# Two-layer trunk with attention, gating, convolution mixing and squared-ReLU feed-forward

A Trainium2 kernel in Tile, and a series of changes to it. Each change is traced through the code, then its result is given.

Weights stream as units of 1024 elements per partition by sync-queue DMA into `wpool`; Scalar copies each into a high F32R part and Vector subtracts to form the low part, both held in `hpool` or, at times, in an extra pool. PE multiplies high and low parts of activations and weights, and sums the products in PSUM tiles, mostly of `pacc`. Evacuation, norms, attention lanes and gating are Python generators which `step` issues between matmuls, paced by estimated engine clocks. Single-buffer PSUM tiles are guarded by the locks `sc`, `tr` and `o`, while semaphores and slot releases are generated from the tile accesses. Each sublayer ends in `sublayer_end`, which normalises `yt`, adds it to `X` and, except at the very end, prepares the next `xhl`.

## The inputs

The reference program's inputs, by name, type and shape:

~~~text
x: float32 [1, 256, 2048]
g_mix_pre: float32 [2, 2048]
g_mix_post: float32 [2, 2048]
w_in: float32 [2, 2048, 5120]
gmlp_w: float32 [2, 8, 128, 128]
gmlp_b: float32 [2, 8, 128]
diff_lam: float32 [2, 4, 64]
diff_subln: float32 [2, 128]
conv_w: float32 [2, 31, 512]
conv_b: float32 [2, 512]
conv_norm: float32 [2, 512]
w_out: float32 [2, 2048, 2048]
g_ffn_pre: float32 [2, 2048]
g_ffn_post: float32 [2, 2048]
w_ff1: float32 [2, 2048, 8192]
w_ff2: float32 [2, 8192, 2048]
~~~

## The kernel

This version passes the check below. Parts that the changes do not touch are left out, as marked.

~~~python
import math
from contextlib import ExitStack
import numpy as np
import concourse.bass as bass
import concourse.tile as tile
from concourse import mybir
from concourse.masks import make_identity
from concourse._compat import with_exitstack
F32 = mybir.dt.float32
F32R = mybir.dt.float32r
BF16 = mybir.dt.bfloat16
AF = mybir.ActivationFunctionType
ALU = mybir.AluOpType
AX = mybir.AxisListType
PSUM = bass.MemoryType.PSUM
P = 128
L = 2
D = 2048
T = 256
GW = 512
FF = 8192
KD = D // P
EPS = 1e-6
TAPS = 31
PAD = TAPS - 1
HALF = 8
N_HEADS_ALL = 12
MASKED = 3.0e38
W_BUFS, H_BUFS, X_BUFS = 3, 6, 2
LAG = 1.5
D_ = 0.13
EARLY = 0.13
HELD = 1
CALM_LAG = 1.0
TURNS = ((0, 0), (0, 1), (0, 2), (1, 0), (1, 1), (1, 2), (0, 3), (1, 3))
SLOPES = 2.0 ** (-8.0 * np.arange(1, N_HEADS_ALL + 1) / N_HEADS_ALL)
DIFF_SLOPES = [float(SLOPES[j]) for j in range(0, N_HEADS_ALL, 3)]
DIL_SLOPES = [float(SLOPES[j]) for j in range(N_HEADS_ALL) if j % 3 != 0]
SCALE = 64 ** -0.5
SLOPE_PAIRS = [(s, s) for s in DIFF_SLOPES] + [tuple(DIL_SLOPES[2 * i : 2 * i + 2]) for i in range(4)]
LAM_INIT = [0.8 - 0.6 * float(np.exp(-0.3 * li)) for li in range(L)]
A_U, A_V, B_Q, B_K, B_V, C_Q, C_K, C_V, D_A, D_G = range(10)
IN_ORDER = []
# ... lines 44 to 55 left out
OUT_GROUPS = (2, 1, 3, 0)
PG_MIX_PRE, PG_FFN_PRE = 0, 16
P_CONV_B, P_CONV_N, P_SUBLN, P_CONV_W = 32, 36, 40, 41
NPAR = P_CONV_W + 4 * TAPS
class Paced:
    written = {}
    def __init__(self, engine, cost, lead=None):
        self.engine, self.cost, self.lead, self.t, self.table = engine, cost, lead, 0.0, None
# ... lines 64 to 79 left out
    def known(self, x):
        n = x.tensor.name
        t, e = self.written.get((n, x.offset // 512)) or self.written.get(n, (0.0, None))
        if e is self:
            t = self.written.get((n, x.offset, 0), (0.0, None))[0] if self.lead else 0.0
        return t + 0.13
def _free(ap):
    return int(np.prod(ap.shape[1:]))
def _pe_cost(name, a):
    return _free(a[0]) * (4 if name == "matmul" and a[1].dtype == F32 else 1) / 2400 + 0.003
def _dve_cost(name, a):
    n = _free(a[1] if name in ("reduce_max", "reduce_sum", "bn_stats") else a[0])
    return ((128 if name == "scalar_tensor_tensor" else 70) + n) / 960
def _act_cost(name, a):
    return (140 + _free(a[0])) / 1200
def _dma_cost(name, a):
    return int(np.prod(a[0].shape)) * 4 / 354e3
@with_exitstack
def trunk_kernel(ctx, tc, xT, xt, wu, par, gpost, gw, gb, lam, ndist, mult, out):
    nc = tc.nc
    ctx.enter_context(tc.manual_schedule())
    const = ctx.enter_context(tc.tile_pool(name="const", bufs=1))
    big = ctx.enter_context(tc.tile_pool(name="big", bufs=1))
    wpool = ctx.enter_context(tc.tile_pool(name="wpool", bufs=W_BUFS))
    hpool = ctx.enter_context(tc.tile_pool(name="hpool", bufs=H_BUFS))
    ev = ctx.enter_context(tc.tile_pool(name="ev", bufs=2))
    st = ctx.enter_context(tc.tile_pool(name="st", bufs=1))
    tiny = ctx.enter_context(tc.tile_pool(name="tiny", bufs=2))
    pacc = ctx.enter_context(tc.tile_pool(name="pacc", bufs=4, space=PSUM))
    psc = ctx.enter_context(tc.tile_pool(name="psc", bufs=1, space=PSUM))
    ptr = ctx.enter_context(tc.tile_pool(name="ptr", bufs=1, space=PSUM))
    po = ctx.enter_context(tc.tile_pool(name="po", bufs=1, space=PSUM))
    tiny.tile([P, 8], F32, tag="even", name="even", bufs=1)
    Paced.written = {}
    G, PE = nc.gpsimd, Paced(nc.tensor, _pe_cost)
    V, S = Paced(nc.vector, _dve_cost, PE), Paced(nc.scalar, _act_cost, PE)
    Q = Paced(nc.sync, _dma_cost, V)
    prm = const.tile([P, L, NPAR], F32, name="prm")
    nc.scalar.dma_start(prm[:, 0, 0:KD], par[:, 0, 0:KD])
    X = big.tile([P, 2, D], F32, name="X")
    ones = const.tile([P, P], F32, name="ones")
    G.memset(ones, 1.0)
    warm = po.tile([P, P], F32, tag="o", name="warm")
    for _ in range(8):
        nc.tensor.matmul(warm, ones, ones, start=True, stop=True)
    epst = const.tile([P, 1], F32, name="epst")
    G.memset(epst, EPS)
    S.activation(tiny.tile([P, 1], F32, tag="pre", name="pre"), epst, AF.Copy)
    nc.gpsimd.dma_start(prm[:, 0, KD:], par[:, 0, KD:])
    nc.gpsimd.dma_start(prm[:, 1, :], par[:, 1, :])
    ndist_sb = const.tile([P, 3 * P], BF16, name="ndist_sb")
    mult_sb = const.tile([P, 3 * P], F32, name="mult_sb")
    ident = const.tile([P, P], F32, name="ident")
    make_identity(nc, ident)
    identb = const.tile([P, P], BF16, name="identb")
    G.tensor_copy(identb, ident)
    nsl = const.tile([P, 8, 2, 2], F32, name="nsl")
    qsc = const.tile([P, 8], F32, name="qsc")
# ... lines 138 to 142 left out
    lamv = const.tile([P, L], F32, name="lamv")
    subg = const.tile([P, L], F32, name="subg")
    bt = const.tile([P, L, 8], F32, name="bt")
    def par_ap(li, c):
        return prm[:, li, c : c + 1]
    def prepare(room):
# ... lines 149 to 151 left out
        ndist_f = ev.tile([P, GW], F32, tag="junk", name="ndist_f", bufs=1)[:, 0 : 3 * P]
# ... lines 153 to 158 left out
        ls = tiny.tile([P, L, 2], F32, tag="ls", name="ls", bufs=1)
        V.reduce_sum(ls, lp, axis=AX.X)
        yield S, V.t + D_
        le = tiny.tile([P, L, 2], F32, tag="le", name="le", bufs=1)
# ... lines 163 to 171 left out
    def load_one(parts=None):
        u = state["dma"]
        if u not in wt:
            wt[u] = wpool.tile([P, HALF * P], F32, tag="w", name=f"w{u}")
        c = slice(0, HALF * P) if parts is None else halves[parts]
        Q.dma_start(wt[u][:, c], wu[u][:, c])
        state["dma"] += parts != 0
    halves = [slice(j * HALF * P // 2, (j + 1) * HALF * P // 2) for j in range(2)]
    def split_part(j):
        u = state["hi"]
        if j == 0:
            wh[u], wl[u] = [hpool.tile([P, HALF * P], F32R, tag=x, name=f"{x}{u}") for x in "hl"]
# ... lines 184 to 195 left out
    def split_hi():
        u = state["hi"]
        pool = room_for(u)
        h = pool.tile([P, HALF * P], F32R, tag="h", name=f"h{u}")
        l = pool.tile([P, HALF * P], F32R, tag="l", name=f"l{u}")
        pool_of[u] = pool
        S.activation(h, wt[u], AF.Copy)
        wh[u], wl[u], hi_at[u] = h, l, S.t
        state["hi"] += 1
    def split_lo():
        u = state["lo"]
        t = wt.pop(u)
        V.tensor_tensor(wl[u], t, wh[u].bitcast(F32), ALU.subtract)
        state["lo"] += 1
        if state["dma"] < n_units:
            load_one()
    def room_for(u):
        used = list(pool_of.values())
        if used.count(hpool) < H_BUFS:
            return hpool
        extra = state["extra"]
        return extra if extra and u < state["extra_to"] and used.count(extra) < X_BUFS else None
    def use(u, low=True):
        state["cur"] = max(state["cur"], u)
        while state["hi"] <= u:
            split_hi()
        if not low:
            return
        while state["lo"] <= u:
            if state["hi"] <= state["lo"]:
                split_hi()
            split_lo()
    def done(u):
        wh.pop(u)
        wl.pop(u)
        pool_of.pop(u)
    unit = [0]
    soon, front, queue, lanes, back = [], [], [], [None, None], []
    held = [0]
    locks, freed = set(), {}
    def take(name):
        while name in locks:
            yield None, lambda: name not in locks
        locks.add(name)
        yield PE, freed.get(name, 0.0) + D_
    def give(name):
        locks.discard(name)
        freed[name] = max(V.t, S.t)
    def behind(engine):
        return engine.t - PE.t < (CALM_LAG if state["end"] else LAG)
    def may(e, now):
        engine, t = e[1:3]
        if engine is None:
            return t()
        if now is not None:
            return t <= now
        return t <= PE.t if engine is PE else t <= max(PE.t, engine.t) and behind(engine)
    def run(e):
        try:
            e[1:3] = next(e[0])
        except StopIteration:
            return False
        return True
    def entry(g):
        return [g, None, lambda: True]
    def split_next(most, now):
        lo, hi = state["lo"], state["hi"]
        if lo < hi and lo - state["cur"] <= most and not state["held"] and (now is not None or hi_at[lo] <= max(PE.t, V.t) and behind(V)):
            split_lo()
            return True
        if (hi < n_units and hi - lo < (W_BUFS if state["end"] else 2) and hi - state["cur"] <= most and room_for(hi)
                and (now is not None or S.known(wt[hi]) <= max(PE.t, S.t) and behind(S))):
            split_hi()
            return True
        return False
    def any_of(lst, now):
        for e in lst:
            if e is not None and may(e, now):
                if not run(e):
                    for x in (soon, front, back):
                        if e in x:
                            x.remove(e)
                    if e in lanes:
                        lanes[lanes.index(e)] = None
                return True
        return False
    def step(now=None):
        for j in range(2):
            if lanes[j] is None and queue:
                lanes[j] = entry(queue.pop(0)(j))
        if split_next(1, now) or any_of(soon[:2], now) or any_of(front, now) or split_next(2, now):
            return True
        if state["calm"]:
            return state["end"] and split_next(H_BUFS + X_BUFS, now)
        return any_of(lanes, now) or any_of(back[:1], now) or split_next(H_BUFS + X_BUFS, now)
    def pump():
        while step():
            pass
    def force(cond):
        now = PE.t
        while not cond():
            if not step() and not step(now):
                now += 0.2
    def later(f, n=1):
        held[0] += n
        def g():
            yield S, t
            yield from f()
            held[0] -= n
        t = PE.t + 0.2
        soon.append(entry(g()))
    def idle():
        return not (soon or front or queue or back or any(ln is not None for ln in lanes))
    def mm_c(ps, u, k, rhs, kk, t=None, parts="hl"):
        w = slice(k * P, (k + 1) * P)
        if t is None and "h" in parts:
            PE.matmul(ps, wh[u][:, w], rhs[:, kk, :], start=kk == 0, stop=False)
        elif t is not None:
            both = lambda x: x.rearrange("p (s t) -> p s t", s=2)[:, :, t * P : (t + 1) * P]
            PE.matmul(both(ps), wh[u][:, w], both(rhs[:, kk, :]), start=kk == 0 and t == 0, stop=False)
        if t != 0 and "l" in parts:
            PE.matmul(ps[:, T:], wl[u][:, w], rhs[:, kk, 0:T], start=False, stop=kk == KD - 1)
    def mm_t(ps, u, w, xhl, kk, t):
        h = xhl[:, kk, t * P : (t + 1) * P]
        l = xhl[:, kk, T + t * P : T + (t + 1) * P]
        PE.matmul(ps, h, wh[u][:, w], start=kk == 0, stop=False)
        PE.matmul(ps, h, wl[u][:, w], start=False, stop=False)
        PE.matmul(ps, l, wh[u][:, w], start=False, stop=kk == KD - 1)
    def unit_c(rhs):
        force(lambda: held[0] < 4)
        ps = pacc.tile([P, 2 * T], F32, tag="acc", name=f"acc{unit[0]}")
        units = range(unit[0], unit[0] + 2)
        unit[0] += 2
        for part in "hl":
            for half, u in enumerate(units):
                use(u, part == "l")
                for k in range(HALF):
                    if k % 2 == 0:
                        pump()
                    mm_c(ps, u, k, rhs, half * HALF + k, parts=part)
                if part == "l":
                    done(u)
        return ps
    def unit_t(xhl, have=None):
        force(lambda: held[0] < 3)
        pss = [pacc.tile([P, GW], F32, tag="acc", name=f"acct{unit[0]}_{t}") for t in range(2)]
        for e in range(8):
            u = unit[0]
            unit[0] += 1
            use(u)
            for k in range(2):
                if have is not None:
                    force(lambda: 2 * e + k in have)
                for t in range(2):
                    pump()
                    mm_t(pss[t], u, slice(k * GW, (k + 1) * GW), xhl, 2 * e + k, t)
            done(u)
        return pss
    def units_t(xhl, n, after):
        c = HALF * P // n
        units = range(unit[0], unit[0] + KD // c)
        unit[0] += KD // c
        for t in range(2):
            force(lambda: held[0] < 4)
            ps = pacc.tile([P, n], F32, tag="acc", name=f"accu{units[0]}_{t}")
            for kk in range(KD):
                u, k = units[kk // c], kk % c
                use(u)
                pump()
                mm_t(ps, u, slice(k * n, (k + 1) * n), xhl, kk, t)
                if t == 1 and k == c - 1:
                    done(u)
            later(lambda ps=ps, t=t: after(ps, t))
    def group_c(rhs, have, order, us):
        force(lambda: held[0] < 2 and "sc" not in locks)
        locks.add("sc")
        pss = [pacc.tile([P, 2 * T], F32, tag="acc", name=f"accg{unit[0]}_{j}") for j in range(3)]
        pss.insert(0, psc.tile([P, 2, GW], F32, tag="sc", name=f"accg{unit[0]}_3")[:, 0, :])
        u0 = unit[0]
        unit[0] += 8
        def summed(j):
            u = ev.tile([P, T], F32, tag="us", name="us", bufs=4)
            yield from evac(pss[j], u)
            us.append(u)
            if j == 0:
                give("sc")
        for q, t in order:
            force(lambda: min(have[t : t + 1] if t is not None else have) > q)
            if t != 0:
                state["held"] = state["held"] and q < HELD
            use(u0 + 2 * q + 1, t != 0)
            for i in range(16):
                j, k = (i // 4, i % 4) if q == 3 or u0 == 0 else (i % 4, i // 4)
                if i % 2 == 0:
                    pump()
                args = lambda k: (pss[j], u0 + 2 * q + j // 2, (j % 2) * 4 + k, rhs, 4 * q + k, t)
                if t is None:
                    mm_c(*args(k), parts="h")
                    for n in range(4 if k == 3 else 0):
                        mm_c(*args(n), parts="l")
                else:
                    mm_c(*args(k))
                if q == 3 and k == 3:
                    later(lambda j=j: summed(j), 1 if j > 0 else 0)
            if t != 0:
                done(u0 + 2 * q)
                done(u0 + 2 * q + 1)
    def evac(ps, u):
        r = ev.tile([P, T], F32, tag="evr", name="evr", bufs=2)
        S.activation(r, ps[:, T:], AF.Copy)
        yield V, S.t + D_
        V.tensor_tensor(u, ps[:, 0:T], r, ALU.add)
        yield V, V.t
    def rsqrt(ss, n, shape, tag):
        a = tiny.tile(shape, F32, tag=tag + "a", name=tag + "a")
        V.tensor_scalar(a, ss, 1.0 / n, EPS, ALU.mult, ALU.add)
        yield S, V.t
        s = tiny.tile(shape, F32, tag=tag + "s", name=tag + "s")
        S.activation(s, ss, AF.Sqrt, bias=epst, scale=1.0 / n)
        yield V, S.t + D_
        r0 = tiny.tile(shape, F32, tag=tag + "r", name=tag + "r0")
        V.reciprocal(r0, s)
        yield V, V.t
        V.tensor_tensor(a, a, r0, ALU.mult)
        yield V, V.t
        V.scalar_tensor_tensor(a, a, -0.5, r0, ALU.mult, ALU.mult)
        yield V, V.t
        r = tiny.tile(shape, F32, tag=tag, name=tag)
        V.scalar_tensor_tensor(r, a, 1.5, r0, ALU.add, ALU.mult)
        return r
    def spread(r, tag):
        yield S, V.t + D_
        dg = ev.tile([P, 2, P], F32, tag="dg", name="dg", bufs=1)
# ... lines 429 to 432 left out
        ps = psc.tile([P, 2, GW], F32, tag="sc", name="spread")[:, 0, 0:T]
# ... lines 434 to 436 left out
        rb = st.tile([P, T], F32, tag=tag, name=tag)
        S.activation(rb, ps, AF.Copy)
        give("sc")
        return rb
    def hi_lo(dst, kk, src, scale=1.0):
        h = dst[:, kk, 0:T]
        S.activation(h, src, AF.Copy, scale=scale)
        yield V, S.t + D_
        if isinstance(scale, float):
            V.tensor_tensor(dst[:, kk, T:], src, h.bitcast(F32), ALU.subtract)
        else:
            V.scalar_tensor_tensor(dst[:, kk, T:], src, scale, h.bitcast(F32), ALU.mult, ALU.subtract)
    def x_square(t, q, sx):
        yield S, 0.0
        junk = ev.tile([P, GW], F32, tag="junk", name="junk", bufs=1)
        S.activation(junk, X[:, t, q * GW : (q + 1) * GW], AF.Square, accum_out=sx[:, t, q : q + 1])
    def x_stats(got, sx=None):
        if sx is None:
            ss = st.tile([P, T], F32, tag="ss", name="ssx")
            for k in range(KD):
                yield S, 0.0
                sq = ss if k == 0 else ev.tile([P, T], F32, tag="sq", name="sq")
# ... lines 459 to 468 left out
        else:
            yield V, S.t + D_
            s2 = tiny.tile([P, 2], F32, tag="s2", name="s2")
# ... lines 472 to 475 left out
    def token_sums(ss):
        ps = po.tile([P, 2], F32, tag="o", name="sums")
        for t in range(2):
            PE.matmul(ps[:, t : t + 1], ss[:, t * P : (t + 1) * P], ones[:, 0:1], start=True, stop=True)
        return ps
    def x_first(xhl, have):
        for k in range(4, KD):
            yield from hi_lo(xhl, k, x_in[:, k, :], par_ap(0, PG_MIX_PRE + k))
            have[0] = have[1] = (k + 1) // 4
            yield S, 0.0
    def y_rms(t, sy, beside):
        yield V, S.t + D_
        ss, a, s, r0, r = [tiny.tile([P, 1], F32, tag=f"y{j}", name=f"y{j}") for j in range(5)]
        V.reduce_sum(ss, sy[:, t, :], axis=AX.X)
        S.activation(s, ss, AF.Sqrt, bias=epst, scale=1.0 / D)
        V.tensor_scalar(a, ss, -0.5 / D, -0.5 * EPS, ALU.mult, ALU.add)
        beside()
        V.reciprocal(r0, s)
        V.scalar_tensor_tensor(a, a, r0, r0, ALU.mult, ALU.mult)
        V.scalar_tensor_tensor(r, a, 1.5, r0, ALU.add, ALU.mult)
        return r
    def turn(t, r, sx, xhl, li, gcol, have):
        yield None, lambda: True
        if t == 0:
            state["turned"] = 0
        for q in range(4):
            n = TURNS.index((t, q))
            place = sum(e[3] < n for e in front if len(e) > 3)
            front.insert(place, entry(turn_part(t, q, n, r, sx, xhl, li, gcol, have)) + [n])
    def turn_part(t, q, n, r, sx, xhl, li, gcol, have):
# ... lines 506 to 513 left out
        ps = pool.tile([P, 4, P], F32, tag=name, name="turned")
# ... lines 515 to 520 left out
        for k in range(4 * q, 4 * q + 4):
            V.scalar_tensor_tensor(
                xhl[:, k, T + t * P : T + (t + 1) * P], ps[:, k % 4, :], par_ap(li, gcol + k),
                xhl[:, k, t * P : (t + 1) * P].bitcast(F32), ALU.mult, ALU.subtract)
        give(name)
        have[t] = q + 1
        front.append(entry(x_square(t, q, sx)))
    def finish(t, r):
        yield V, 0.0
        for n in range(4):
            c = slice(GW * n, GW * (n + 1))
            V.scalar_tensor_tensor(X[:, t, c], yt[:, t, c], r, X[:, t, c], ALU.mult, ALU.add)
            Q.dma_start(out[:, t, c], X[:, t, c])
    def y_block(ps, t, c, n, add, sy):
        y = yt[:, t, c]
        if add:
            yield V, 0.0
            V.tensor_tensor(y, ps, y, ALU.add)
            ps = y
            yield S, V.t + D_
        if sy is not None:
            junk = ev.tile([P, GW], F32, tag="junk", name="junk", bufs=1)
            S.activation(junk[:, 0 : c.stop - c.start], ps, AF.Square, accum_out=sy[:, t, n : n + 1])
            if n == 4:
                return ps
            yield V, 0.0
            V.tensor_tensor(y, ps, gpb[:, c], ALU.mult)
        elif not add:
            S.activation(y, ps, AF.Copy)
    def sublayer_end(rhs, first, add, li, gcol, n0=0):
        nonlocal xhl
        sy = tiny.tile([P, 2, 5], F32, tag="sy", name="sy", bufs=1)
        sx = tiny.tile([P, 2, 4], F32, tag="sx", name="sx", bufs=1)
        have, us = [0, 0], []
        pss = first
        for n in range(3):
            if pss is None:
                pss = unit_t(rhs)
            for t in range(2):
                later(lambda ps=pss[t], t=t, n=n: y_block(ps, t, slice(GW * n, GW * (n + 1)), n, add, sy))
            pss = None
        def last_in(ps, t, n):
            c = slice(T * (n + 3), T * (n + 4))
            y = yield from y_block(ps, t, c, n, add, sy)
            if n == 4:
                state["calm"] = state["held"] = state["end"] = li is not None
                r = yield from y_rms(t, sy, lambda: V.tensor_tensor(yt[:, t, c], y, gpb[:, c], ALU.mult))
                g = finish(t, r) if li is None else turn(t, r, sx, xhl, li, gcol, have)
                front.insert(0, entry(g))
        if li is not None:
            xhl = big.tile([P, KD, 2 * T], F32R, tag="xhl", name="xhl")
        units_t(rhs, T, lambda ps, t: last_in(ps, t, 3))
        sqrt_soon()
        units_t(rhs, T, lambda ps, t: last_in(ps, t, 4))
        if li is None:
            force(idle)
            return None, None
        state["calm"] = True
        group_c(xhl, have, ((0, 0), (1, 0), (2, 0), (0, 1), (1, 1), (2, 1), (3, None)), us)
        state["calm"] = state["end"] = False
        return us, sx
    def sqrt_soon():
        t = tiny.tile([P, 1], F32, tag="pre", name="pre")
        S.activation(t, epst, AF.Sqrt)
    def conv_in(a, g):
        yield S, V.t + D_
        S.activation(g, g, AF.Sigmoid)
        yield V, S.t + D_
        h = mx.tile([P, PAD + T], F32, tag="ch", name="ch", bufs=4)
        G.memset(h[:, 0:PAD], 0.0)
        V.tensor_tensor(h[:, PAD:], a, g, ALU.mult)
        return h
    def conv_gen(li, parts, mhl, ready):
        acc = mx.tile([P, 4, T], F32, tag="cacc", name="cacc", bufs=1)
# ... lines 595 to 605 left out
        ss = st.tile([P, T], F32, tag="ss", name="css")
        S.activation(ss, acc[:, 0, :], AF.Square)
        for i in range(1, 4):
            sq = ev.tile([P, T], F32, tag="sq", name="sq")
# ... lines 610 to 631 left out
    COL = (slice(0, P), slice(P, 3 * P))
    def scores(pr, q, k, s2, nm):
        yield PE, V.t + D_
        yield from take("sc")
        ps = psc.tile([P, 2, GW], F32, tag="sc", name="sc")
        for j in range(2):
            PE.matmul(ps[:, j, 0 : 3 * P], identb, ndist_sb, start=True, stop=False)
        for b in range(2):
            for j in range(2):
                r = slice(64 * j, 64 * j + 64)
                PE.matmul(ps[:, j, COL[b]], q[r, b * P : (b + 1) * P], k[r, 0 : (b + 1) * P], start=False, stop=b == 1)
        scored.append(1)
        yield V, PE.t + D_
        m = tiny.tile([P, 2, 2], F32, tag=nm + "m", name="m", bufs=1)
# ... lines 646 to 648 left out
        yield V, V.t
        V.tensor_tensor(m, m, nsl[:, pr], ALU.mult)
        yield S, V.t + D_
        l = tiny.tile([P, 2, 2], F32, tag=nm + "l", name="l", bufs=1)
        for j in range(2):
            for b in range(2):
                S.activation(s2[:, j, COL[b]], ps[:, j, COL[b]], AF.Exp, bias=m[:, j, b : b + 1], scale=SLOPE_PAIRS[pr][j], accum_out=l[:, j, b : b + 1])
            yield S, 0.0
        give("sc")
        yield V, S.t + D_
        return l
    def transposed(p, nm):
        yield from take("tr")
        ps = ptr.tile([P, 3, P], F32, tag="tr", name="tr")
        for b in range(3):
            PE.transpose(ps[:, b, :], p[:, b * P : (b + 1) * P], ident)
        yield S, PE.t + D_
        pt = mx.tile([P, 3, P], F32, tag=nm + "pt", name="pt", bufs=1)
        S.activation(pt, ps, AF.Copy)
        give("tr")
        yield PE, S.t + D_
        return pt
    def values(o, c0, pt, v, w):
        PE.matmul(o[:, 0, c0], pt[:, 0, :], v[:, 0, w], start=True, stop=True)
        PE.matmul(o[:, 1, c0], pt[:, 1, :], v[:, 0, w], start=True, stop=False)
        PE.matmul(o[:, 1, c0], pt[:, 2, :], v[:, 1, w], start=False, stop=True)
    def turned(on, mhl, kk, scale, ready):
        yield PE, S.t + D_
        yield from take("tr")
        ps = ptr.tile([P, T], F32, tag="tr", name="trd")
        for b in range(2):
            PE.transpose(ps[:, b * P : (b + 1) * P], on[:, b, :], ident)
        yield S, PE.t + D_
        yield from hi_lo(mhl, kk, ps, scale)
        give("tr")
        ready.add(kk)
    def dil_gen(lane, li, pr, q, k, v, mhl, ready):
        nm = f"n{lane}"
        p = mx.tile([P, 2, 3 * P], F32, tag=nm + "s2", name="p2", bufs=1)
        yield from scores(4 + pr, q, k, p, nm)
        l = tiny.tile([P, 2, 2], F32, tag=nm + "l2", name="l2", bufs=1)
        for j in range(2):
            for b in range(2):
                V.scalar_tensor_tensor(p[:, j, COL[b]], p[:, j, COL[b]], 1.0, mult_sb[:, COL[b]], ALU.mult, ALU.mult, accum_out=l[:, j, b : b + 1])
                yield V, 0.0
        V.reciprocal(l, l)
        yield PE, V.t + D_
        pt = yield from transposed(p[:, 0], nm)
        yield from take("o")
        o = po.tile([P, 2, P], F32, tag="o", name="od")
        values(o, slice(0, 64), pt, v, slice(128 * pr, 128 * pr + 64))
        pt = yield from transposed(p[:, 1], nm)
        values(o, slice(64, 128), pt, v, slice(128 * pr + 64, 128 * pr + 128))
        yield S, PE.t + D_
        on = mx.tile([P, 2, P], F32, tag=nm + "on", name="on", bufs=1)
        for b in range(2):
            for j in range(2):
                S.activation(on[:, b, 64 * j : 64 * j + 64], o[:, b, 64 * j : 64 * j + 64], AF.Copy, scale=l[:, j, b : b + 1])
        give("o")
        yield from turned(on, mhl, pr, 1.0, ready)
    def diff_gen(lane, li, h, q, k, v, mhl, ready):
        nm = f"n{lane}"
        p = mx.tile([P, 2, 3 * P], F32, tag=nm + "s2", name="p2", bufs=1)
        l = yield from scores(h, q, k, p, nm)
        V.reciprocal(l, l)
        yield V, V.t
        V.tensor_scalar(l[:, 1], l[:, 1], lamv[:, li : li + 1], None, ALU.mult)
        yield S, V.t + D_
        for b in range(2):
            S.activation(p[:, 1, COL[b]], p[:, 1, COL[b]], AF.Copy, scale=l[:, 1, b : b + 1])
        for b in range(2):
            yield V, S.t + D_ if b == 0 else 0.0
            V.scalar_tensor_tensor(p[:, 0, COL[b]], p[:, 0, COL[b]], l[:, 0, b : b + 1], p[:, 1, COL[b]], ALU.mult, ALU.subtract)
        yield PE, V.t + D_
        pt = yield from transposed(p[:, 0], nm)
        yield from take("o")
        o = po.tile([P, 2, P], F32, tag="o", name="ob")
        values(o, slice(0, P), pt, v, slice(h * P, (h + 1) * P))
        yield S, PE.t + D_
        ss = tiny.tile([P, 2], F32, tag=nm + "oss", name="oss", bufs=1)
        on = mx.tile([P, 2, P], F32, tag=nm + "on", name="onb", bufs=1)
        for b in range(2):
            S.activation(on[:, b, :], o[:, b, :], AF.Square, accum_out=ss[:, b : b + 1])
        yield V, S.t + D_
        rs = yield from rsqrt(ss, P, [P, 2], nm + "ors")
        yield S, V.t + D_
        for b in range(2):
            S.activation(on[:, b, :], o[:, b, :], AF.Copy, scale=rs[:, b : b + 1])
        give("o")
        yield from turned(on, mhl, 4 + h, subg[:, li : li + 1], ready)
    def gate_gen(lane, li, vn, wT, done_z):
        for c in range(2):
            yield V, S.t + D_
            s6 = tiny.tile([P, 6], F32, tag="s6", name="s6")
            V.bn_stats(s6, vn[:, c, :])
            yield V, V.t
            mv = tiny.tile([P, 2], F32, tag="mv", name="mv")
            V.bn_aggr(mv, s6)
            yield V, V.t
            rs = yield from rsqrt(mv[:, 1:2], 1, [P, 1], "vrs")
            yield V, V.t
            V.tensor_scalar(vn[:, c, :], vn[:, c, :], mv[:, 0:1], rs, ALU.subtract, ALU.mult)
            yield PE, V.t + D_
            yield from take("o")
            z = po.tile([P, 8, 64], F32, tag="o", name="z")
            for g in range(8):
                PE.matmul(z[:, g, :], wT[:, g, :], vn[:, c, 64 * g : 64 * g + 64], start=True, stop=True)
            yield V, PE.t + D_
            V.tensor_tensor(vn[:, c, :].rearrange("p (g d) -> p g d", g=8), z, bt[:, li, :].unsqueeze(2).to_broadcast([P, 8, 64]), ALU.add)
            give("o")
            done_z.append(c)
    def gate_out(lane, u, z, done_z, mhl, ready):
        for c in range(2):
            yield None, lambda: c in done_z
            yield V, V.t
            V.tensor_tensor(u[:, c, :], u[:, c, :], z[:, c, :], ALU.mult)
            yield PE, V.t + D_
            yield from take("tr")
            ps = ptr.tile([P, 4, P], F32, tag="tr", name="tra")
            for j in range(4):
                PE.transpose(ps[:, j, :], u[:, c, j * P : (j + 1) * P], ident)
            yield S, PE.t + D_
            h, l = mhl[:, 12:16, c * P : (c + 1) * P], mhl[:, 12:16, T + c * P : T + (c + 1) * P]
            S.activation(h, ps, AF.Copy)
            yield V, S.t + D_
            V.tensor_tensor(l, ps, h.bitcast(F32), ALU.subtract)
            give("tr")
        ready.update(range(12, 16))
    def mtile(tag, bufs):
        return mx.tile([P, T], F32, tag=tag, name=tag, bufs=bufs)
    x_in = big.tile([P, KD, T], F32, tag="mhl", name="x_in")
    def load_x(a, b):
        Q.dma_start(x_in[:, a:b, :], xT[:, a:b, :])
# ... lines 782 to 789 left out
    for li in range(L):
        rx = []
        if li == 0:
            us = []
            sx = None
            xhl = big.tile([P, KD, 2 * T], F32R, tag="xhl", name="xhl")
            have = [0, 0]
            g = x_first(xhl, have)
            for u in range(2):
                for j in range(2):
                    parts = [split_part(j)]
                    if u == 0:
                        parts = [hi_lo(xhl, 2 * j + k, x_in[:, 2 * j + k, :], par_ap(0, PG_MIX_PRE + 2 * j + k)) for k in range(2)] + parts
                    for _ in range(2):
                        for p in parts:
                            next(p, None)
                if u == 0:
                    load_x(8, 12)
            have[0] = have[1] = 1
            for u in range(2, 4):
                for _ in range(4):
                    next(g)
                use(u)
                if u == 2:
                    load_x(12, 16)
            front.append(entry(g))
            state["calm"] = True
            group_c(xhl, have, [(q, None) for q in range(4)], us)
            state["calm"] = False
            front.append(entry(x_stats(rx)))
        else:
            front.append(entry(x_stats(rx, sx)))
        if li > 0:
            state["extra"] = None
            ffn.close()
        mix = ExitStack()
        mx = mix.enter_context(tc.tile_pool(name=f"mx{li}", bufs=2, reuse_waits="tile"))
        parts, chans, vtok, scored, started, ready, done_z = {}, {}, {}, [], 0, set(), []
        if li == 0:
            room = mx.tile([P, 4 * T], F32, tag="cacc", name="room", bufs=1)
            back.append(entry(prepare(room)))
        def chan_in(grp, i, c, ps=None):
            if ps is not None:
                c = mtile("dag", 3) if grp in (D_A, D_G) else mtile("qk", 4)
                yield from evac(ps, c)
            else:
                yield V, 0.0
            if grp in (B_Q, C_Q):
                pr = i + (4 if grp == C_Q else 0)
                V.scalar_tensor_tensor(c, c, qsc[:, pr : pr + 1], rx[0], ALU.mult, ALU.mult)
            else:
# ... lines 841 to 846 left out
            elif grp == B_K:
                queue.append(lambda lane: diff_gen(lane, li, i, chans[B_Q, i], c, vtok[B_V], mhl, ready))
        def tok_in(grp, pss, vs):
            for t in range(2):
                yield S, 0.0
                S.activation(vs[:, t, :], pss[t], AF.Gelu_apprx_tanh if grp in (A_V, A_U) else AF.Copy, scale=rx[1][:, t : t + 1])
            if grp == A_V:
                queue.append(lambda lane: gate_gen(lane, li, vs, wT, done_z))
            elif grp == A_U:
                queue.append(lambda lane: gate_out(lane, vs, vtok[A_V], done_z, mhl, ready))
        for n, (kind, grp, i) in enumerate(IN_ORDER[4:]):
            if kind == "t":
                pss = unit_t(xhl)
                if n == 0:
                    force(lambda: rx)
                    mhl = big.tile([P, KD, 2 * T], F32R, tag="mhl", name=f"mhl{li}")
# ... lines 863 to 868 left out
                vtok[grp] = vs = mx.tile([P, 2, GW], F32, tag="g4", name="vt", bufs=4)
                later(lambda grp=grp, pss=pss, vs=vs: tok_in(grp, pss, vs), 2)
                if grp == B_V:
                    wT = mx.tile([P, 8, P], F32, tag="g4", name="wT", bufs=4)
# ... lines 873 to 888 left out
        fp = ffn.enter_context(tc.tile_pool(name=f"fp{li}", bufs=1, reuse_waits="tile"))
        state["extra"] = ffn.enter_context(tc.tile_pool(name=f"hx{li}", bufs=X_BUFS, reuse_waits="tile"))
        state["extra_to"] = (li + 1) * (n_units // L) + 8
        def utile():
            return fp.tile([P, T], F32, tag="u", name="u", bufs=4)
        def gain(i):
            g = fp.tile([P, D], F32, tag="gpb", name="gpb")
            G.dma_start(g, gpost[i, li].partition_broadcast(P))
            return g
        yt = fp.tile([P, 2, D], F32, tag="yt", name="yt")
# ... lines 899 to 902 left out
        yt = fp.tile([P, 2, D], F32, tag="yt", name="yt")
        gpb = gain(1)
        for blk in range(4):
            fhl = big.tile([P, KD, 2 * T], F32R, tag="mhl", name=f"f{li}_{blk}")
            ready = set()
            def f_in(u, j, ps=None, fhl=fhl, ready=ready):
                if ps is not None:
                    u = utile()
                    yield from evac(ps, u)
                else:
                    yield V, 0.0
                V.tensor_tensor(u, u, rx[0], ALU.mult)
                yield V, V.t
                V.scalar_tensor_tensor(u, u, 0.0, u, ALU.max, ALU.mult)
                yield S, V.t + D_
                yield from hi_lo(fhl, j, u)
                ready.add(j)
# ... lines 920 to 929 left out
            while j < KD:
                ps = unit_c(xhl)
                later(lambda ps=ps, j=j: f_in(None, j, ps))
                j += 1
            pss = unit_t(fhl, ready)
            if blk == 3:
                args = (None, None) if li == L - 1 else (li + 1, PG_MIX_PRE)
                us, sx = sublayer_end(fhl, pss, True, *args)
                continue
            for n in range(4):
                if n > 0:
                    pss = unit_t(fhl)
                for t in range(2):
                    later(lambda ps=pss[t], t=t, n=n, blk=blk: y_block(ps, t, slice(GW * n, GW * (n + 1)), n, blk > 0, None))
    ffn.close()
def _pack_weights(w_in, w_out, w_ff1, w_ff2):
    parts = []
    def blocked(w):
        k, n = w.shape
        return w.reshape(k // 1024, 8, P, n // P, P).transpose(3, 0, 2, 1, 4).reshape(n // P, k // 1024, P, 1024)
    def tokens(w):
        n = w.shape[1]
        return w.reshape(-1, 1024 // n, P, n).transpose(0, 2, 1, 3).reshape(-1, P, 1024)
    def grouped(b):
        b = b.reshape(2, 2, 2, P, 2, 4 * P)
        return b.transpose(2, 4, 0, 3, 1, 5).reshape(-1, P, 1024)
    def ending(w):
        return [tokens(w[:, n * GW : (n + 1) * GW]) for n in range(3)] + [tokens(w[:, n * T : (n + 1) * T]) for n in (6, 7)]
    for li in range(L):
        w = w_in[li]
        first = []
        rest = []
        for kind, grp, i in IN_ORDER:
            if kind == "c":
                b = blocked(w[:, grp * GW + i * P : grp * GW + (i + 1) * P])[0]
            else:
                b = tokens(w[:, grp * GW : (grp + 1) * GW])
            (first if len(first) < 4 else rest).append(b)
        parts.append(grouped(np.stack(first)))
        parts += rest
        wo = np.concatenate([w_out[li][g * GW : (g + 1) * GW] for g in OUT_GROUPS])
        parts += ending(wo)
        f1 = blocked(w_ff1[li])
        for blk in range(4):
            b = f1[blk * KD : (blk + 1) * KD]
            if blk == 0:
                parts.append(grouped(b[:4]))
                b = b[4:]
            parts.append(b.reshape(-1, P, 1024))
            b = w_ff2[li][blk * D : (blk + 1) * D]
            parts += ending(b) if blk == 3 else [tokens(b[:, n * GW : (n + 1) * GW]) for n in range(4)]
    return np.ascontiguousarray(np.concatenate(parts))
def _shape_constants():
    r = np.arange(P)
    own = r[:, None] - r[None, :]
    d = np.stack([own, own + P, own], 1)
    dist = np.where(d >= 0, -d, -MASKED).astype(np.float32)
    mult = np.where(d >= 0, (d <= 128) * 1 + (d % 4 == 0) * 1 + (d % 16 == 0) * 1, 0).astype(np.float32)
    return dist, mult
def kernel(x, g_mix_pre, g_mix_post, w_in, gmlp_w, gmlp_b, diff_lam, diff_subln,
           conv_w, conv_b, conv_norm, w_out, g_ffn_pre, g_ffn_post, w_ff1, w_ff2):
    import concourse.bacc as _bacc
    from concourse.bass_utils import run_bass_kernel_spmd as _run
    def cols(a):
        return np.asarray(a).reshape(L, -1, P).transpose(2, 0, 1)
# ... lines 995 to 999 left out
    arrays = {
        "xT": np.asarray(x)[0].reshape(T, KD, P).transpose(2, 1, 0),
        "xt": np.asarray(x)[0].reshape(2, P, D).transpose(1, 0, 2),
        "wu": _pack_weights(*f),
# ... lines 1004 to 1009 left out
        "mult": mult.reshape(P, 3 * P),
    }
    arrays = {f"in_{k}": np.ascontiguousarray(v) for k, v in arrays.items()}
    nc = _bacc.Bacc("TRN2", target_bir_lowering=False, num_devices=1)
    args = [nc.dram_tensor(n, a.shape, mybir.dt.from_np(a.dtype), kind="ExternalInput").ap() for n, a in arrays.items()]
    args.append(nc.dram_tensor("out_0", (P, 2, D), F32, kind="ExternalOutput").ap())
    with tile.TileContext(nc) as tc:
# ... lines 1017 to 1021 left out
~~~

## The check

Each version is built for the chip and then run in the instruction-level simulator with its race detector on. The run must end, and the outputs must be finite and agree with the reference within bounds. A version can fail by a data race (a PSUM bank conflict among them), a semaphore race, a deadlock, NaN or inf, wrong values, a read of memory that it has not written, or a refusal by the build. The simulator fills memory that was never written with NaN and refuses most reads of bytes that still belong to an earlier tile. Tile gives a tile its slot at its first write; tiles of one tag take their slots in the order in which the code first writes them, while other ready work may be reordered; a deadlock over slots is found when the kernel is built.

## Change 1, to the kernel above

~~~diff
--- before.py
+++ after.py
@@ -954,7 +954,7 @@
         b = b.reshape(2, 2, 2, P, 2, 4 * P)
         return b.transpose(2, 4, 0, 3, 1, 5).reshape(-1, P, 1024)
     def ending(w):
-        return [tokens(w[:, n * GW : (n + 1) * GW]) for n in range(3)] + [tokens(w[:, n * T : (n + 1) * T]) for n in (6, 7)]
+        return [tokens(w[:, n * GW : (n + 1) * GW]) for n in range(4)]
     for li in range(L):
         w = w_in[li]
         first = []
@@ -1010,7 +1010,7 @@
         "mult": mult.reshape(P, 3 * P),
     }
     arrays = {f"in_{k}": np.ascontiguousarray(v) for k, v in arrays.items()}
-    nc = _bacc.Bacc("TRN2", target_bir_lowering=False, num_devices=1)
+    nc = _bacc.Bacc("TRN2", target_bir_lowering=False, num_devices=1, dynamic_dma_scratch_size=4096)
     args = [nc.dram_tensor(n, a.shape, mybir.dt.from_np(a.dtype), kind="ExternalInput").ap() for n, a in arrays.items()]
     args.append(nc.dram_tensor("out_0", (P, 2, D), F32, kind="ExternalOutput").ap())
     with tile.TileContext(nc) as tc:
~~~

The change packs the last 512 columns of each ending matrix as one 512-wide block rather than two 256-wide blocks, and sets `dynamic_dma_scratch_size=4096`. Two things are to be checked: whether the order in which `ending` lays out these columns is the order in which `units_t` slices its units, and whether the 4096-byte scratch holds the descriptors of every `gpsimd` DMA.

`ending` now hands columns 1536 to 2047 to `tokens` as one block with n = 512, so a unit holds 1024 // 512 = 2 contraction blocks of 512 columns. `sublayer_end` still calls `units_t(rhs, T, ...)` twice: `c = HALF * P // n` is 4 and the slice is `slice(k * n, (k + 1) * n)` with n = 256. Both layouts fill 8 units, so the count stays right.

In the first unit k = 0 reads block 0, columns 1536 to 1791, as meant. At k = 1 the slice is block 0, columns 1792 to 2047, multiplied by input block 1; k = 2 pairs weight block 1 with input block 2. The first call's four units hold only blocks 0 to 7, yet meet all 16 input blocks.

The printed `gpsimd` DMAs move one run per partition. The Trainium skill's DMA page counts 9 descriptors a side on each of 16 engines, 9 × 16 = 144 bytes an engine, under 4096. The scratch holds each of these; the last 512 columns are wrong, and `y_rms` spreads the error to every column.

Verdict: it gives wrong values.

Result: the version gave wrong values.

~~~text
output 0 (1, 256, 2048): relative error 6.603e-01 (under 2e-2 is asked for); farthest at (0, 9, 1701): -5.852880954742432 for 5.008391380310059
~~~

## Change 2, to the kernel above

~~~diff
--- before.py
+++ after.py
@@ -657,7 +657,7 @@
         give("sc")
         yield V, S.t + D_
         return l
-    def transposed(p, nm):
+    def transposed(p, nm, j=0):
         yield from take("tr")
         ps = ptr.tile([P, 3, P], F32, tag="tr", name="tr")
         for b in range(3):
@@ -692,20 +692,24 @@
                 V.scalar_tensor_tensor(p[:, j, COL[b]], p[:, j, COL[b]], 1.0, mult_sb[:, COL[b]], ALU.mult, ALU.mult, accum_out=l[:, j, b : b + 1])
                 yield V, 0.0
         V.reciprocal(l, l)
-        yield PE, V.t + D_
-        pt = yield from transposed(p[:, 0], nm)
+        yield S, V.t + D_
+        for j in range(2):
+            for b in range(2):
+                S.activation(p[:, j, COL[b]], p[:, j, COL[b]], AF.Copy, scale=l[:, j, b : b + 1])
+        yield PE, S.t + D_
+        pts = []
+        for j in range(2):
+            pts.append((yield from transposed(p[:, j], nm, j)))
         yield from take("o")
-        o = po.tile([P, 2, P], F32, tag="o", name="od")
-        values(o, slice(0, 64), pt, v, slice(128 * pr, 128 * pr + 64))
-        pt = yield from transposed(p[:, 1], nm)
-        values(o, slice(64, 128), pt, v, slice(128 * pr + 64, 128 * pr + 128))
-        yield S, PE.t + D_
-        on = mx.tile([P, 2, P], F32, tag=nm + "on", name="on", bufs=1)
+        o = po.tile([P, T], F32, tag="o", name="od")
         for b in range(2):
             for j in range(2):
-                S.activation(on[:, b, 64 * j : 64 * j + 64], o[:, b, 64 * j : 64 * j + 64], AF.Copy, scale=l[:, j, b : b + 1])
+                w = slice(128 * pr + 64 * j, 128 * pr + 64 * j + 64)
+                PE.matmul(o[64 * j : 64 * j + 64, b * P : T], v[:, b, w], pts[j][:, b : 2] if b == 0 else pts[j][:, 2], start=b == 0, stop=b == 1)
+        yield S, PE.t + D_
+        yield from hi_lo(mhl, pr, o)
         give("o")
-        yield from turned(on, mhl, pr, 1.0, ready)
+        ready.add(pr)
     def diff_gen(lane, li, h, q, k, v, mhl, ready):
         nm = f"n{lane}"
         p = mx.tile([P, 2, 3 * P], F32, tag=nm + "s2", name="p2", bufs=1)
~~~

The change normalises the dilated heads' probabilities before transposing them, and multiplies so that the head output lands already transposed in `o`. Two things are to be checked: whether each `pt` tile in `pts` keeps its slot until the matmuls that read it have run, and whether the `start` and `stop` flags make each region of `o` sum exactly its own terms.

Both `transposed` calls of `dil_gen` allocate `pt` with `tag=nm + "pt"` and `bufs=1`; the new `j` does not enter the tag. The first tile's readers are the matmuls with j = 0, at b = 0 and b = 1, written after the loop that fills `pts`. The second tile needs its slot at `S.activation(pt, ps, AF.Copy)`, which waits until the matmul b = 1, j = 0 has run.

That matmul stands behind b = 0, j = 1. Both write `o`, 1,024 bytes in one bank, and the Trainium skill's TensorE page has matmuls start in program order. The one in front reads `pts[1]`, the tile without a slot: two live tiles, one slot, and the circle closes. Weight splits behind that activation in Scalar's FIFO stall, the three `w` slots stay full, and the next load waits too.

The flags are right: the two `start` matmuls clear different quadrants, and b = 1 adds only to columns 128 to 255, which b = 0 wrote.

Verdict: it deadlocks.

Result: the version deadlocked.

~~~text
DeadlockException: Deadlock detected!
Tile pt_1195 (needed by I-1196, InstActivation from kernel.py::78) is waiting for a slot of tag 'n0pt' of pool 'mx0' (bufs=1); all of that tag's slots are held by pt_1171.
Tile w39_1252 (needed by I-1253, InstDMACopy from kernel.py::78) is waiting for a slot of tag 'w' of pool 'wpool' (bufs=3); all of that tag's slots are held by w36_1097, w37_1144, w38_1163.
If the tiles on a line above must be live at the same time, raise bufs= for their tag or give some of them another tag.
  line 1020, in kernel: with tile.TileContext(nc) as tc:
~~~

## Change 3, to the kernel above

~~~diff
--- before.py
+++ after.py
@@ -657,13 +657,13 @@
         give("sc")
         yield V, S.t + D_
         return l
-    def transposed(p, nm):
+    def transposed(p, nm, j=0):
         yield from take("tr")
         ps = ptr.tile([P, 3, P], F32, tag="tr", name="tr")
         for b in range(3):
             PE.transpose(ps[:, b, :], p[:, b * P : (b + 1) * P], ident)
         yield S, PE.t + D_
-        pt = mx.tile([P, 3, P], F32, tag=nm + "pt", name="pt", bufs=1)
+        pt = mx.tile([P, 3, P], F32, tag=f"{nm}pt{j}", name="pt", bufs=1)
         S.activation(pt, ps, AF.Copy)
         give("tr")
         yield PE, S.t + D_
@@ -692,20 +692,24 @@
                 V.scalar_tensor_tensor(p[:, j, COL[b]], p[:, j, COL[b]], 1.0, mult_sb[:, COL[b]], ALU.mult, ALU.mult, accum_out=l[:, j, b : b + 1])
                 yield V, 0.0
         V.reciprocal(l, l)
-        yield PE, V.t + D_
-        pt = yield from transposed(p[:, 0], nm)
+        yield S, V.t + D_
+        for j in range(2):
+            for b in range(2):
+                S.activation(p[:, j, COL[b]], p[:, j, COL[b]], AF.Copy, scale=l[:, j, b : b + 1])
+        yield PE, S.t + D_
+        pts = []
+        for j in range(2):
+            pts.append((yield from transposed(p[:, j], nm, j)))
         yield from take("o")
-        o = po.tile([P, 2, P], F32, tag="o", name="od")
-        values(o, slice(0, 64), pt, v, slice(128 * pr, 128 * pr + 64))
-        pt = yield from transposed(p[:, 1], nm)
-        values(o, slice(64, 128), pt, v, slice(128 * pr + 64, 128 * pr + 128))
-        yield S, PE.t + D_
-        on = mx.tile([P, 2, P], F32, tag=nm + "on", name="on", bufs=1)
+        o = po.tile([P, T], F32, tag="o", name="od")
         for b in range(2):
             for j in range(2):
-                S.activation(on[:, b, 64 * j : 64 * j + 64], o[:, b, 64 * j : 64 * j + 64], AF.Copy, scale=l[:, j, b : b + 1])
+                w = slice(128 * pr + 64 * j, 128 * pr + 64 * j + 64)
+                PE.matmul(o[64 * j : 64 * j + 64, b * P : T], v[:, b, w], pts[j][:, b : 2] if b == 0 else pts[j][:, 2], start=b == 0, stop=b == 1)
+        yield S, PE.t + D_
+        yield from hi_lo(mhl, pr, o)
         give("o")
-        yield from turned(on, mhl, pr, 1.0, ready)
+        ready.add(pr)
     def diff_gen(lane, li, h, q, k, v, mhl, ready):
         nm = f"n{lane}"
         p = mx.tile([P, 2, 3 * P], F32, tag=nm + "s2", name="p2", bufs=1)
~~~

The change normalises the dilated heads' probabilities before transposing, gives the two transposed tiles separate tags, and produces the head output already transposed in `o`. Two things are to be checked: whether the `start` flags on the two partition halves of `o` leave each other's partial sums intact, and whether the `pt0` and `pt1` tiles of both lanes fit in `mx` and outlive their readers.

The j = 0 matmuls write partitions 0 to 63 of `o`, the j = 1 matmuls 64 to 127: two quadrants each. The Trainium skill's PSUM page limits what a starting matmul clears to its bank times the quadrants it writes. With `start=b == 0` each half is cleared once, by a matmul writing all 256 columns from `v[:, 0, w]` and `pt` blocks 0 and 1. Then b = 1 adds block 2 with `v[:, 1, w]` to columns 128 to 255, whose bits are set. Neither half disturbs the other.

A `pt` tile is 3 × 128 × 4 = 1,536 bytes per partition; four tags replace two, adding 3,072. The printed tiles of `const`, `big`, `wpool`, `hpool`, `ev` and `mx` reach about 202 KiB of 208 usable, leaving 6 KiB for the 1 KiB tiles of `st` and the small ones of `tiny`. A lane runs one generator at a time, so the next write of either tag comes after these matmuls in code and waits for them; they need only tiles already in separate slots.

Verdict: it passes the check.

Result: the version passed the check.

## Change 4, on top of change 3

~~~diff
--- before.py
+++ after.py
@@ -26,12 +26,13 @@
 HALF = 8
 N_HEADS_ALL = 12
 MASKED = 3.0e38
-W_BUFS, H_BUFS, X_BUFS = 3, 6, 2
+W_BUFS, H_BUFS, X_BUFS = 4, 7, 2
 LAG = 1.5
 D_ = 0.13
 EARLY = 0.13
 HELD = 1
 CALM_LAG = 1.0
+LEAD = 5
 TURNS = ((0, 0), (0, 1), (0, 2), (1, 0), (1, 1), (1, 2), (0, 3), (1, 3))
 SLOPES = 2.0 ** (-8.0 * np.arange(1, N_HEADS_ALL + 1) / N_HEADS_ALL)
 DIFF_SLOPES = [float(SLOPES[j]) for j in range(0, N_HEADS_ALL, 3)]
@@ -218,6 +219,8 @@
     def use(u, low=True):
         state["cur"] = max(state["cur"], u)
         while state["hi"] <= u:
+            while state["hi"] not in wt:
+                split_lo()
             split_hi()
         if not low:
             return
@@ -351,21 +354,23 @@
                     mm_t(pss[t], u, slice(k * GW, (k + 1) * GW), xhl, 2 * e + k, t)
             done(u)
         return pss
-    def units_t(xhl, n, after):
-        c = HALF * P // n
-        units = range(unit[0], unit[0] + KD // c)
-        unit[0] += KD // c
-        for t in range(2):
-            force(lambda: held[0] < 4)
-            ps = pacc.tile([P, n], F32, tag="acc", name=f"accu{units[0]}_{t}")
-            for kk in range(KD):
-                u, k = units[kk // c], kk % c
-                use(u)
-                pump()
-                mm_t(ps, u, slice(k * n, (k + 1) * n), xhl, kk, t)
-                if t == 1 and k == c - 1:
-                    done(u)
-            later(lambda ps=ps, t=t: after(ps, t))
+    def units_end(xhl, after):
+        units = range(unit[0], unit[0] + 8)
+        unit[0] += 8
+        force(lambda: held[0] < 3)
+        pss = [pacc.tile([P, GW], F32, tag="acc", name=f"acce{units[0]}_{t}") for t in range(2)]
+        for e in range(8 + LEAD):
+            for t, n in ((0, e), (1, e - LEAD)):
+                if not 0 <= n < 8:
+                    continue
+                use(units[n])
+                for k in range(2):
+                    pump()
+                    mm_t(pss[t], units[n], slice(k * GW, (k + 1) * GW), xhl, 2 * n + k, t)
+                if t == 1:
+                    done(units[n])
+                if n == 7:
+                    later(lambda t=t: after(pss[t], t))
     def group_c(rhs, have, order, us):
         force(lambda: held[0] < 2 and "sc" not in locks)
         locks.add("sc")
@@ -541,7 +546,7 @@
         if sy is not None:
             junk = ev.tile([P, GW], F32, tag="junk", name="junk", bufs=1)
             S.activation(junk[:, 0 : c.stop - c.start], ps, AF.Square, accum_out=sy[:, t, n : n + 1])
-            if n == 4:
+            if n == 3:
                 return ps
             yield V, 0.0
             V.tensor_tensor(y, ps, gpb[:, c], ALU.mult)
@@ -559,19 +564,18 @@
             for t in range(2):
                 later(lambda ps=pss[t], t=t, n=n: y_block(ps, t, slice(GW * n, GW * (n + 1)), n, add, sy))
             pss = None
-        def last_in(ps, t, n):
-            c = slice(T * (n + 3), T * (n + 4))
-            y = yield from y_block(ps, t, c, n, add, sy)
-            if n == 4:
-                state["calm"] = state["held"] = state["end"] = li is not None
-                r = yield from y_rms(t, sy, lambda: V.tensor_tensor(yt[:, t, c], y, gpb[:, c], ALU.mult))
-                g = finish(t, r) if li is None else turn(t, r, sx, xhl, li, gcol, have)
-                front.insert(0, entry(g))
+        def last_in(ps, t):
+            c = slice(3 * GW, 4 * GW)
+            y = yield from y_block(ps, t, c, 3, add, sy)
+            state["calm"] = state["end"] = li is not None
+            state["held"] = li is not None and t == 1
+            r = yield from y_rms(t, sy, lambda: V.tensor_tensor(yt[:, t, c], y, gpb[:, c], ALU.mult))
+            g = finish(t, r) if li is None else turn(t, r, sx, xhl, li, gcol, have)
+            front.insert(0, entry(g))
         if li is not None:
             xhl = big.tile([P, KD, 2 * T], F32R, tag="xhl", name="xhl")
-        units_t(rhs, T, lambda ps, t: last_in(ps, t, 3))
         sqrt_soon()
-        units_t(rhs, T, lambda ps, t: last_in(ps, t, 4))
+        units_end(rhs, last_in)
         if li is None:
             force(idle)
             return None, None
@@ -752,15 +756,18 @@
             rs = yield from rsqrt(mv[:, 1:2], 1, [P, 1], "vrs")
             yield V, V.t
             V.tensor_scalar(vn[:, c, :], vn[:, c, :], mv[:, 0:1], rs, ALU.subtract, ALU.mult)
+        for g0 in (0, 4):
             yield PE, V.t + D_
             yield from take("o")
-            z = po.tile([P, 8, 64], F32, tag="o", name="z")
-            for g in range(8):
-                PE.matmul(z[:, g, :], wT[:, g, :], vn[:, c, 64 * g : 64 * g + 64], start=True, stop=True)
+            z = po.tile([P, 4, 2, 64], F32, tag="o", name="z")
+            for g in range(4):
+                PE.matmul(z[:, g], wT[:, g0 + g, :], vn[:, :, 64 * (g0 + g) : 64 * (g0 + g) + 64], start=True, stop=True)
             yield V, PE.t + D_
-            V.tensor_tensor(vn[:, c, :].rearrange("p (g d) -> p g d", g=8), z, bt[:, li, :].unsqueeze(2).to_broadcast([P, 8, 64]), ALU.add)
+            V.tensor_tensor(
+                vn[:, :, 64 * g0 : 64 * g0 + 256].rearrange("p c (g d) -> p g c d", g=4), z,
+                bt[:, li, g0 : g0 + 4].unsqueeze(2).unsqueeze(3).to_broadcast([P, 4, 2, 64]), ALU.add)
             give("o")
-            done_z.append(c)
+        done_z.extend(range(2))
     def gate_out(lane, u, z, done_z, mhl, ready):
         for c in range(2):
             yield None, lambda: c in done_z
@@ -816,6 +823,7 @@
                 use(u)
                 if u == 2:
                     load_x(12, 16)
+                    load_one()
             front.append(entry(g))
             state["calm"] = True
             group_c(xhl, have, [(q, None) for q in range(4)], us)
@@ -958,7 +966,7 @@
         b = b.reshape(2, 2, 2, P, 2, 4 * P)
         return b.transpose(2, 4, 0, 3, 1, 5).reshape(-1, P, 1024)
     def ending(w):
-        return [tokens(w[:, n * GW : (n + 1) * GW]) for n in range(3)] + [tokens(w[:, n * T : (n + 1) * T]) for n in (6, 7)]
+        return [tokens(w[:, n * GW : (n + 1) * GW]) for n in range(4)]
     for li in range(L):
         w = w_in[li]
         first = []
@@ -1014,7 +1022,7 @@
         "mult": mult.reshape(P, 3 * P),
     }
     arrays = {f"in_{k}": np.ascontiguousarray(v) for k, v in arrays.items()}
-    nc = _bacc.Bacc("TRN2", target_bir_lowering=False, num_devices=1)
+    nc = _bacc.Bacc("TRN2", target_bir_lowering=False, num_devices=1, dynamic_dma_scratch_size=4096)
     args = [nc.dram_tensor(n, a.shape, mybir.dt.from_np(a.dtype), kind="ExternalInput").ap() for n, a in arrays.items()]
     args.append(nc.dram_tensor("out_0", (P, 2, D), F32, kind="ExternalOutput").ap())
     with tile.TileContext(nc) as tc:
~~~

The change replaces `units_t` with a staggered 512-wide `units_end`, packs weights to match, computes `z` in group halves, enlarges the weight pools and shrinks the DMA scratch. Two things are to be checked: whether `hpool` has a slot for every unit that `LEAD` keeps live between the two token halves, and whether the enlarged pools fit in SBUF beside the smaller scratch.

At step e, `units_end` runs `use(units[n])` for n = e before `done` of unit e - 5, so six units are live. When `use` must split, five are held; `H_BUFS` is 7 per tag, and `split_next` asks `room_for` first. `hpool` has the slots.

The enlarged pools gain one `w`, one `h` and one `l` tile, 3 × 4,096 = 12,288 bytes per partition. The scratch falls from the 16 KiB of the Trainium skill's SBUF page to 4,096 bytes, giving back exactly 12,288.

`sy` is still `tiny.tile([P, 2, 5], ...)`. Its only writer is `accum_out=sy[:, t, n : n + 1]` in `y_block`: the loop passes n = 0, 1, 2, and `last_in` now passes 3, once for each `t`. Column 4 has no writer. `y_rms` then issues `V.reduce_sum(ss, sy[:, t, :], axis=AX.X)` over all five columns, four written and one not, first at the end of layer 0's first sublayer. On a chip the leftover bytes would enter `ss` and the norm as well, so the read of unwritten memory is a real fault.

Verdict: it reads memory that it has not written, or goes out of bounds.

Result: the version read memory that it had not written, or went out of bounds.

~~~text
RuntimeError: Attempt to read data for sbuf tensor sy_2938 (id: 481) accessed memory that's partially uninitialized
~~~

## Change 5, on top of change 3

~~~diff
--- before.py
+++ after.py
@@ -32,6 +32,7 @@
 EARLY = 0.13
 HELD = 1
 CALM_LAG = 1.0
+LEAD = 5
 TURNS = ((0, 0), (0, 1), (0, 2), (1, 0), (1, 1), (1, 2), (0, 3), (1, 3))
 SLOPES = 2.0 ** (-8.0 * np.arange(1, N_HEADS_ALL + 1) / N_HEADS_ALL)
 DIFF_SLOPES = [float(SLOPES[j]) for j in range(0, N_HEADS_ALL, 3)]
@@ -218,6 +219,8 @@
     def use(u, low=True):
         state["cur"] = max(state["cur"], u)
         while state["hi"] <= u:
+            while state["hi"] not in wt:
+                split_lo()
             split_hi()
         if not low:
             return
@@ -351,21 +354,23 @@
                     mm_t(pss[t], u, slice(k * GW, (k + 1) * GW), xhl, 2 * e + k, t)
             done(u)
         return pss
-    def units_t(xhl, n, after):
-        c = HALF * P // n
-        units = range(unit[0], unit[0] + KD // c)
-        unit[0] += KD // c
-        for t in range(2):
-            force(lambda: held[0] < 4)
-            ps = pacc.tile([P, n], F32, tag="acc", name=f"accu{units[0]}_{t}")
-            for kk in range(KD):
-                u, k = units[kk // c], kk % c
-                use(u)
-                pump()
-                mm_t(ps, u, slice(k * n, (k + 1) * n), xhl, kk, t)
-                if t == 1 and k == c - 1:
-                    done(u)
-            later(lambda ps=ps, t=t: after(ps, t))
+    def units_end(xhl, after):
+        units = range(unit[0], unit[0] + 8)
+        unit[0] += 8
+        force(lambda: held[0] < 3)
+        pss = [pacc.tile([P, GW], F32, tag="acc", name=f"acce{units[0]}_{t}") for t in range(2)]
+        for e in range(8 + LEAD):
+            for t, n in ((0, e), (1, e - LEAD)):
+                if not 0 <= n < 8:
+                    continue
+                use(units[n])
+                for k in range(2):
+                    pump()
+                    mm_t(pss[t], units[n], slice(k * GW, (k + 1) * GW), xhl, 2 * n + k, t)
+                if t == 1:
+                    done(units[n])
+                if n == 7:
+                    later(lambda t=t: after(pss[t], t))
     def group_c(rhs, have, order, us):
         force(lambda: held[0] < 2 and "sc" not in locks)
         locks.add("sc")
@@ -541,7 +546,7 @@
         if sy is not None:
             junk = ev.tile([P, GW], F32, tag="junk", name="junk", bufs=1)
             S.activation(junk[:, 0 : c.stop - c.start], ps, AF.Square, accum_out=sy[:, t, n : n + 1])
-            if n == 4:
+            if n == 3:
                 return ps
             yield V, 0.0
             V.tensor_tensor(y, ps, gpb[:, c], ALU.mult)
@@ -559,19 +564,18 @@
             for t in range(2):
                 later(lambda ps=pss[t], t=t, n=n: y_block(ps, t, slice(GW * n, GW * (n + 1)), n, add, sy))
             pss = None
-        def last_in(ps, t, n):
-            c = slice(T * (n + 3), T * (n + 4))
-            y = yield from y_block(ps, t, c, n, add, sy)
-            if n == 4:
-                state["calm"] = state["held"] = state["end"] = li is not None
-                r = yield from y_rms(t, sy, lambda: V.tensor_tensor(yt[:, t, c], y, gpb[:, c], ALU.mult))
-                g = finish(t, r) if li is None else turn(t, r, sx, xhl, li, gcol, have)
-                front.insert(0, entry(g))
+        def last_in(ps, t):
+            c = slice(3 * GW, 4 * GW)
+            y = yield from y_block(ps, t, c, 3, add, sy)
+            state["calm"] = state["end"] = li is not None
+            state["held"] = li is not None and t == 1
+            r = yield from y_rms(t, sy, lambda: V.tensor_tensor(yt[:, t, c], y, gpb[:, c], ALU.mult))
+            g = finish(t, r) if li is None else turn(t, r, sx, xhl, li, gcol, have)
+            front.insert(0, entry(g))
         if li is not None:
             xhl = big.tile([P, KD, 2 * T], F32R, tag="xhl", name="xhl")
-        units_t(rhs, T, lambda ps, t: last_in(ps, t, 3))
         sqrt_soon()
-        units_t(rhs, T, lambda ps, t: last_in(ps, t, 4))
+        units_end(rhs, last_in)
         if li is None:
             force(idle)
             return None, None
@@ -663,7 +667,7 @@
         for b in range(3):
             PE.transpose(ps[:, b, :], p[:, b * P : (b + 1) * P], ident)
         yield S, PE.t + D_
-        pt = mx.tile([P, 3, P], F32, tag=f"{nm}pt{j}", name="pt", bufs=1)
+        pt = mx.tile([P, 3, P], F32, tag=nm + "pt", name="pt", bufs=1)
         S.activation(pt, ps, AF.Copy)
         give("tr")
         yield PE, S.t + D_
@@ -752,15 +756,18 @@
             rs = yield from rsqrt(mv[:, 1:2], 1, [P, 1], "vrs")
             yield V, V.t
             V.tensor_scalar(vn[:, c, :], vn[:, c, :], mv[:, 0:1], rs, ALU.subtract, ALU.mult)
+        for g0 in (0, 4):
             yield PE, V.t + D_
             yield from take("o")
-            z = po.tile([P, 8, 64], F32, tag="o", name="z")
-            for g in range(8):
-                PE.matmul(z[:, g, :], wT[:, g, :], vn[:, c, 64 * g : 64 * g + 64], start=True, stop=True)
+            z = po.tile([P, 4, 2, 64], F32, tag="o", name="z")
+            for g in range(4):
+                PE.matmul(z[:, g], wT[:, g0 + g, :], vn[:, :, 64 * (g0 + g) : 64 * (g0 + g) + 64], start=True, stop=True)
             yield V, PE.t + D_
-            V.tensor_tensor(vn[:, c, :].rearrange("p (g d) -> p g d", g=8), z, bt[:, li, :].unsqueeze(2).to_broadcast([P, 8, 64]), ALU.add)
+            V.tensor_tensor(
+                vn[:, :, 64 * g0 : 64 * g0 + 256].rearrange("p c (g d) -> p g c d", g=4), z,
+                bt[:, li, g0 : g0 + 4].unsqueeze(2).unsqueeze(3).to_broadcast([P, 4, 2, 64]), ALU.add)
             give("o")
-            done_z.append(c)
+        done_z.extend(range(2))
     def gate_out(lane, u, z, done_z, mhl, ready):
         for c in range(2):
             yield None, lambda: c in done_z
~~~

The change replaces `units_t` with a staggered 512-wide `units_end`, computes `z` in group halves, and gives every `pt` tile of a lane one tag. Two things are to be checked: whether the blocks that `ending` packs are laid out as `units_end` slices them, and whether a lane's single `pt` slot is free when the second tile of `pts` is first written.

`ending` is untouched: a unit of columns 1536 to 1791 holds four contraction blocks of 256 columns. `units_end` slices `slice(k * GW, (k + 1) * GW)`, so k = 0 joins blocks 0 and 1 as one 512-wide operand for input block 0. That is a fault of values. `sy` also keeps five columns while `y_block` now writes n = 0 to 3, leaving one unwritten under `V.reduce_sum`. Both can show only once instructions run.

In the version it starts from, `dil_gen` fills `pts` with two tiles before any matmul reads them. Under `tag=nm + "pt"` with `bufs=1` they share one slot. The second tile's `S.activation(pt, ps, AF.Copy)` waits for the first tile's last reader, b = 1 with j = 0. On PE that matmul stands behind b = 0 with j = 1, which writes the same bank of `o` and reads the second tile. The circle closes; weight splits behind the activation stall, and the three `w` slots stay full. Slots are dealt at build, so this deadlock is met first.

Verdict: it deadlocks.

Result: the version deadlocked.

~~~text
DeadlockException: Deadlock detected!
Tile pt_1195 (needed by I-1196, InstActivation from kernel.py::79) is waiting for a slot of tag 'n0pt' of pool 'mx0' (bufs=1); all of that tag's slots are held by pt_1171.
Tile w39_1252 (needed by I-1253, InstDMACopy from kernel.py::79) is waiting for a slot of tag 'w' of pool 'wpool' (bufs=3); all of that tag's slots are held by w36_1097, w37_1144, w38_1163.
If the tiles on a line above must be live at the same time, raise bufs= for their tag or give some of them another tag.
  line 1027, in kernel: with tile.TileContext(nc) as tc:
~~~
